# A change to a kernel

A Trainium2 kernel in raw Bass. Each change is traced through the code before it is run; then its result is given, and at the end why.

## The inputs

From the reference program:

~~~python
D_MODEL = 1024
BATCH = 1
SEQ = 512
DEPTH = 1
MIX_WIDTH = D_MODEL
A_HEADS = 4
A_DV = MIX_WIDTH // 2 // A_HEADS
A_DK = A_DV // 2
B_HEADS = 4
B_DV = MIX_WIDTH // 2 // B_HEADS
B_DK = B_DV // 2
A_QK = A_HEADS * A_DK
A_V = A_HEADS * A_DV
B_QK = B_HEADS * B_DK
B_V = B_HEADS * B_DV
GLA_RANK = 16
GLA_GATE_TEMP = 16.0
CONV_W = 3
D_FF = 2816
CHUNK = 64
EPS = 1e-6
IN_WIDTHS = (2 * A_QK, A_V, A_V, 4 * A_HEADS, B_QK, B_QK, B_V, B_V, 2 * GLA_RANK)
IN_COLS = 2 * A_QK + A_V + A_V + 4 * A_HEADS + B_QK + B_QK + B_V + B_V + 2 * GLA_RANK
DEPTH_2 = 2
N_EVEN = (DEPTH_2 + 1) // 2
N_ODD = DEPTH_2 // 2
MEM_LEN = 256
XA_HEADS = 4
XA_HEAD_DIM = D_MODEL // XA_HEADS
POOL_W = D_MODEL // 2
POOL_WINDOWS = (2, 4, 8, 16)
N_POOL_GROUPS = len(POOL_WINDOWS)
POOL_GROUP = POOL_W // N_POOL_GROUPS
CONV_W_2 = D_MODEL // 2
CONV_K = 31
MLA_HEADS = 16
QK_NOPE = 64
QK_ROPE = 32
V_HEAD = 64
Q_LORA = 384
KV_LORA = 256
ROPE_THETA = 10000.0
Q_BLOCK = 128
FFN_CONV_K = 3
NEG = -1e30
def setup_inputs(seed=0):
    out = dict(first_inputs(seed))
    for name, value in second_inputs(seed + 1).items():
        if name != "x":
            out[name + "_2"] = value
    return out
def setup_inputs(seed=0):
    import zlib
    import numpy as np
    out = dict(_drawn_inputs(seed))
    spreads = {}
    factors = {'mlstm_conv_b': 3.42,
     'gla_b': 8.0,
     'ffn_conv_b': 4.706,
     'norm_mix_g_2': 8.0,
     'norm_xa_g_2': 8.0,
     'norm_mem_g_2': 8.0,
     'norm_ffn_g_2': 8.0,
     'ffn_conv_b_2': 8.0,
     'pool_scale_2': 8.0,
     'conv_dw_b_2': 22.59,
     'conv_ln_g_2': 21.65,
     'conv_ln_b_2': 30.372,
     'mla_q_norm_g_2': 8.0,
     'mla_kv_norm_g_2': 8.0,
     'final_norm_g_2': 8.419}
    for name, (base, spread) in spreads.items():
        noise = np.random.default_rng([zlib.crc32(name.encode()), seed]).standard_normal(out[name].shape)
        drawn = base * np.exp(spread * noise) if base else spread * noise
        out[name] = __import__('jax').numpy.asarray(drawn.astype(out[name].dtype))
    for name, factor in factors.items():
        out[name] = (out[name] * factor).astype(out[name].dtype)
    return out
~~~

## The kernel

This version passes the check below. Parts that the changes do not touch are left out, as marked.

~~~python
import numpy as np
import concourse.bass as bass
from concourse import mybir
from contextlib import ExitStack
F32 = mybir.dt.float32
F32R = mybir.dt.float32r
I32 = mybir.dt.int32
ALU = mybir.AluOpType
ACT = mybir.ActivationFunctionType
AX = mybir.AxisListType
P = 128
S = 512
D = 1024
KD = D // P
NB = S // P
MEM = 256
# ... lines 17 to 19 left out
RING = 4
# ... lines 21 to 74 left out
SEQ = []
# ... lines 76 to 78 left out
    elif _n in ("a_v", "b_qk"):
# ... lines 80 to 91 left out
    elif _n in ("w_dq", "k_nope", "q_pe", "q_nope"):
# ... lines 93 to 95 left out
POS = {_key: _i for _i, _key in enumerate(SEQ)}
MEMORY = [POS[_n, _i] for _n in ("a_o", "b_r") for _i in range(4)]
GATES = len(MEMORY)
# ... lines 99 to 166 left out
TILE0, _at = {}, 0
for _n, _ in TILES:
    if _n not in TILE0:
        TILE0[_n] = _at
        _at += sum(len(_c) for _m, _c in TILES if _m == _n)
BANK, TURN, TILE_DONE = [0] * _at, [0] * _at, [None] * _at
# ... lines 173 to 182 left out
    elif _n in ("b_v", "q_pe") and _i < 3 or _n == "mla_v" and 4 <= _i < 7:
        _others += 1
        TILE_DONE[_t] = ("tile", _others)
    elif _n in ("a_v", "b_v", "q_pe"):
        TILE_DONE[_t] = ("unit", POS[_n, _count[_n] - 1] + 1)
    elif _n in ("mem_k0a", "mem_k0b"):
# ... lines 189 to 191 left out
    elif _n in _count:
# ... lines 193 to 197 left out
NORMS = ["mix_pre", "ffn_pre", "mem0", "mix2_0", "mem1", "xa0", "ffn2_0", "mix2_1", "xa1", "ffn2_1"]
# ... lines 199 to 208 left out
POSTS = {"post0": ("w_out", (("norm_b", 2), ("w_out", 6))), "post1": ("ff0_d2", (("ff0_d2", 2), ("ff0_d2", 5)))}
def key_tile(i):
    return TILE0["mem_k0a"] + i // 2 if i < 4 else TILE0["mem_k0b"] + i - 4
def program(nc, x_t, mem_t, positions, weights, pool_w, gla_w2, vecs, consts, masks, out):
    ctx = ExitStack()
    with ctx:
# ... lines 215 to 221 left out
        def sem(name):
            return ctx.enter_context(nc.semaphore(name))
        XT = at("XT", [P, KD, S])
        hn_at = place[0]
        hnH = at("hnH", [P, KD, S], F32R)
        hnL = at("hnL", [P, KD, S], F32R)
        act_at = place[0]
        actH = at("actH", [P, KD, S], F32R)
        actL = at("actL", [P, KD, S], F32R)
        mix_at = place[0]
        MIX = at("MIX", [P, KD, S])
# ... lines 233 to 244 left out
        ssq = at("ssq", [P, S])
        sq = at("sq", [P, 2, S])
# ... lines 247 to 257 left out
        Y = at("Y", [P, NB, 4, P], offset=o); o += 8256
# ... lines 259 to 263 left out
        decayed = (run0, run1)
        gateO = at("gateO", [P, 4, S], offset=o)
# ... lines 266 to 281 left out
        gateR = at("gateR", [P, 4, S], offset=mix_at)
        PM0 = at("PM0", [P, NB, S], offset=mix_at)
        PM = [PM0, PM1]
        fade1 = at("fade1", [P, 2, 2, S], offset=mix_at + 4 * KB2)
# ... lines 286 to 296 left out
        fades = at("fades", [P, 2, S], offset=o); o += 2 * KB2
# ... lines 298 to 356 left out
        def v(name, i=0):
            return VT[:, VEC[name] + i:VEC[name] + i + 1]
        def c(name, w=P):
            return CT[:, CONST[name]:CONST[name] + w]
        ident, ones, past, future = c("ident"), c("ones"), c("past"), c("future")
        upto, since, twice, neg_future = c("upto"), c("since"), c("twice"), c("neg_future")
        bank = [ctx.enter_context(nc.psum_tensor(f"bank{i}", [P, S], F32)) for i in range(8)]
# ... lines 364 to 367 left out
        tile_done = sem("tile_done")
# ... lines 369 to 374 left out
        hi_ready, hn_ready = sem("hi_ready"), sem("hn_ready")
        rstd_ready = sem("rstd_ready")
        v_step, a_step = sem("v_step"), sem("a_step")
        out_done = sem("out_done")
        named = {}
        def sig(name):
            if name not in named:
                named[name] = sem(name)
            return named[name]
        def tile_wait(eng, n):
            kind, count = TILE_DONE[n]
            eng.wait_ge(unit_done if kind == "unit" else tile_done, count)
        def gone_wait(eng, n):
            eng.wait_ge(evacuated[BANK[n]], TURN[n] + 1)
        def free(ins, n):
            ins.then_inc(evacuated[BANK[n]], 1)
        def psum(n):
            return bank[BANK[n]]
        def walk(t, rows, first, dims):
            a = t[rows, 0, 0:1]
            return bass.AP(a.tensor, a.offset + first, [list(a.ap[0])] + [d for d in dims if d[1] > 1])
# ... lines 396 to 408 left out
        NORM = {n: i for i, n in enumerate(NORMS)}
        WIDTH = {n: w for n, _, w in UNITS}
        COUNT = {n: k for n, k, _ in UNITS}
        LAST = {n: max(POS[n, i] for i in range(k)) + 1 for n, k, _ in UNITS}
        block = ctx.enter_context(nc.Block())
        runs = []
# ... lines 415 to 421 stand in the diff
        @block.sync
        def _(sp):
            def load(u, slot, w):
                sp.dma_start(raw[:, slot, 0:w], weights[u, :, 0:w]).then_inc(loaded[slot], 16)
            def exchange():
                for i in range(4):
                    gone_wait(sp, TILE0["a_qk"] + i)
                for pair in range(2):
                    for half in range(2):
                        sp.dma_start(qkO[64 - 64 * half:P - 64 * half, pair, :, :],
                                     qkA[64 * half:64 * half + 64, pair::2, :]).then_inc(sig("exchanged"), 16)
            for u0, n, w, kind, ahead in runs:
# ... lines 434 to 436 left out
                while i0 < n and (u0 + i0 < RING or (n - i0) % RING):
                    if u0 + i0 >= RING:
                        sp.wait_ge(split, u0 + i0 - RING + 1)
# ... lines 440 to 457 left out
        def _(pool):
# ... lines 459 to 462 left out
            def split_lead():
                pool.wait_ge(loaded[0], 16)
                src = raw[:, 0, 0:8 * 48].rearrange("p (k c) -> p k c", k=KD)
                hi, lo = (t[:, 0, 0:8 * 48].rearrange("p (k c) -> p k c", k=KD) for t in (wH, wL))
                parts = ((slice(0, 32), slice(16, 48)), (slice(32, 48), slice(0, 16)))
                for to, at_ in parts:
                    ins = nc.gpsimd.tensor_tensor(hi[:, :, to], src[:, :, at_],
                                                  nothing.unsqueeze(1).broadcast_to([P, KD, at_.stop - at_.start]), ALU.add)
                ins.then_inc(hi_split, 1)
                pool.wait_ge(hi_split, 1)
                for to, at_ in parts:
                    ins = nc.gpsimd.tensor_tensor(lo[:, :, to], src[:, :, at_], hi[:, :, to].bitcast(F32), ALU.subtract)
                ins.then_inc(split, 1)
            def split_unit(u, slot, turn, w):
# ... lines 477 to 480 left out
                nc.gpsimd.tensor_tensor(wL[:, slot, 0:w], raw[:, slot, 0:w], wH[:, slot, 0:w].bitcast(F32),
                                        ALU.subtract).then_inc(split, 1)
            def probabilities(h):
                for t, b, _, o in SCORE_AT:
                    probs = EM[:, h % 2, b, 0:(b + 1) * P]
                    if o != 2:
# ... lines 487 to 497 stand in the diff
                            slot = (u0 + j) % RING
                            pool.wait_ge(sig("memory_hi"), i * RING + (taken[0] + j + 1))
                            nc.gpsimd.tensor_tensor(wL[:, slot, 0:w], raw[:, slot, 0:w],
                                                    wH[:, slot, 0:w].bitcast(F32), ALU.subtract).then_inc(split, 1)
# ... lines 502 to 504 left out
                while i0 < n and (u0 + i0 < RING or (n - i0) % RING):
                    u = u0 + i0
# ... lines 507 to 520 left out
        def _(pe):
            mm = nc.tensor.matmul
            def claim(n):
                if TURN[n] > 0:
                    pe.wait_ge(evacuated[BANK[n]], TURN[n])
            def three(out_, aH, aL, bH, bL, first, last):
                mm(out_, aH, bH, start=first, stop=False)
                mm(out_, aH, bL, start=False, stop=False)
# ... lines 529 to 535 stand in the diff
                    if k == 0:
                        pe.wait_ge(split, u + 1)
                        claim(n)
                    cut = slice(k * P, k * P + P)
                    last = three(psum(n)[:, 0:cols], wH[:, u % RING, cut], wL[:, u % RING, cut],
                                 bH[:, k, :], bL[:, k, :], k == 0, k == kd - 1)
                    if k == kd - 1:
# ... lines 543 to 550 stand in the diff
                            part(i, k)
                    if at_ in after:
                        after[at_]()
            def project_natural(name, aH, aL, kd, blocks, tile0, u0, units, after={}):
                for i in range(units):
                    u = u0 + i
                    pe.wait_ge(split, u + 1)
                    ks = [k for k in (2 * i, 2 * i + 1) if k < kd]
# ... lines 559 to 570 left out
            def row_sums(n, norm, cols=S):
                pe.wait_ge(sq_used, SQ_END[norm])
                claim(n)
                mm(psum(n)[:, 0:cols], ones, ssq[:, 0:cols], start=True, stop=True).then_inc(tile_done, 1)
            def col_sums(n, norm, blocks=NB):
# ... lines 576 to 579 left out
                last.then_inc(tile_done, 1)
# ... lines 581 to 593 left out
            def feed_forward(f, norm):
                for t, chunks in enumerate(THIRDS):
                    if t == 0:
                        project(f"ff{f}_gu0", hnH, hnL, ready=lambda k: wait_hn(norm, k), lead=3 if f == 0 else 2,
                                after={3 if f == 0 else 1: lambda: row_sums(TILE0[f"row_sum_f{f}"], norm)})
                    else:
                        project(f"ff{f}_gu{t}", hnH, hnL)
                    project(f"ff{f}_d{t}", actH, actL, kd=chunks, lead=2,
                            after={3: lambda: row_sums(TILE0["mem_sums"], "mem", MEM)} if (f, t) == (0, 0) else {},
                            ready=lambda k: gone_wait(pe, TILE0[f"ff{f}_gu{t}"] + 2 * k + 1))
# ... lines 604 to 635 left out
            def cumulate():
# ... lines 637 to 640 left out
                for heads, tri in ((slice(0, 4), upto), (slice(4, 8), since)):
                    mm(sums[:, :, heads], tri, logf[:, :, heads], start=True, stop=False)
                    for apart in range(1, NB):
                        later, earlier = slice(apart, NB), slice(0, NB - apart)
                        to, src = (later, earlier) if heads.start == 0 else (earlier, later)
# ... lines 646 to 762 left out
            def turn_head(h):
# ... lines 764 to 768 left out
                last.then_inc(tile_done, 1)
            def head_sum(h):
# ... lines 771 to 773 left out
                mm(psum(n)[:, :], ones, sq[:, h % 2, :], start=True, stop=True).then_inc(tile_done, 1)
            for cc in range(2):
                for lev in range(10):
# ... lines 777 to 780 left out
                    elif lev > 1:
                        pe.wait_ge(sig("level_qk"), cc * 8 + lev - 1)
# ... lines 783 to 785 left out
                    for half in range(2 if lev == 9 else 1):
                        for hh in range(2):
                            claim(tile0 + (2 * hh + half if lev == 9 else hh))
                        for j in ((2 * half, 2 * half + 1) if lev == 9 else range(NB)):
                            for hh in range(2):
                                rows = slice(64 * hh, 64 * hh + 64)
                                n = tile0 + (2 * hh + half if lev == 9 else hh)
                                own = slice(j * P, j * P + P)
# ... lines 794 to 808 left out
                                if j == (2 * half + 1 if lev == 9 else NB - 1):
                                    last.then_inc(tile_done, 1)
                    if cc == 1 and lev in (1, 3, 5, 7):
                        turn_head(lev // 2)
                for hh in range(2):
# ... lines 814 to 824 left out
                    for j in range(NB):
                        to = slice(256, 512) if j < 2 else slice(0, 256)
                        last = mm(psum(n)[:, to], val[j], P2[:, hh, j, :], start=False, stop=(j == NB - 1))
                    last.then_inc(tile_done, 1)
            head_sum(0)
            head_sum(1)
            def mixed_ready(k):
                if k == 2:
                    head_sum(2)
                    head_sum(3)
                gone_wait(pe, TILE0["y_turn"] + k if k < 4 else TILE0["norm_b"] + k - 4)
# ... lines 836 to 844 stand in the diff
            post_sums("post1")
            for i in (1, 2, 3):
                memory_key(i)
            def cross_attention(l):
                norm = f"xa{l}"
                project(f"xq{l}", hnH, hnL, ready=lambda k: wait_hn(norm, k), lead=2,
                        after={1: lambda: row_sums(TILE0[f"row_sum_x{l}"], norm)})
                base = TILE0[f"xatt{l}"]
                def scores(h):
                    for pair in range(2):
# ... lines 855 to 862 left out
                        last.then_inc(tile_done, 1)
                def turn(h):
                    for pair in range(2):
# ... lines 866 to 872 left out
                        last.then_inc(tile_done, 1)
                def values(h):
                    gone_wait(pe, xtile(base, "t", h, 1))
                    for f in range(2):
# ... lines 877 to 881 left out
                        last.then_inc(tile_done, 1)
# ... lines 883 to 886 left out
                    if h > 0:
                        values(h - 1)
                turn(3)
# ... lines 890 to 896 stand in the diff
                n = TILE0["pool"] + g
                pe.wait_ge(sig("pooled"), g + 1)
                claim(n)
                mm(psum(n)[:, :], pwt[:, g, :], pooled[:, g, :], start=True, stop=True).then_inc(tile_done, 1)
            def memory_values(l, g, after={}):
                project_natural(f"mem_v{l}", memH[l], memL[l], KD, 2, TILE0[f"mem_v{l}"] + 2 * g,
                                POS[f"mem_v{l}", 4 * g], 4, after=after)
            def conv_mean():
# ... lines 905 to 909 left out
                mm(psum(n)[:, :], ones, ssq[:, :], start=False, stop=True).then_inc(tile_done, 1)
            def conv_variance():
# ... lines 912 to 916 left out
                last.then_inc(tile_done, 1)
# ... lines 918 to 921 left out
            project("mem_k1", memH[1], memL[1], cols=MEM, ready=lambda k: wait_hn("mem1", k), lead=2,
                    after={1: lambda: pool_group(1), 5: lambda: pool_group(2)})
# ... lines 924 to 1124 left out
        def _(act):
            step, nsq = [0], [0]
            run = nc.scalar.activation
            def link(ins):
                step[0] += 1
                ins.then_inc(a_step, 1)
                act.wait_ge(a_step, step[0])
# ... lines 1132 to 1154 left out
            def memory_high(i):
                u = MEMORY[i]
                act.wait_ge(loaded[u % RING], 16 * (u // RING + 1))
                act.wait_ge(unit_done, u - RING + 1)
                run(wH[:, u % RING, :], raw[:, u % RING, :], ACT.Copy).then_inc(sig("memory_hi"), 1)
# ... lines 1160 to 1207 left out
            def conv_middle(i):
                act.wait_ge(sig("qk_in"), i + 1)
                run(psum(TILE0["a_qk"] + i)[:, :], cpad[:, i % 2, 2:2 + S], ACT.Identity, bias=v("mconv_b", i),
                    scale=v("mconv_w", 3 * i + 1)).then_inc(sig("conv_mid"), 1)
# ... lines 1212 to 1231 left out
            free(run(guardC[:, :, :, :], psum(n)[:, 0:64].rearrange("p (d b h) -> p d b h", d=2, b=NB), ACT.Exp,
                     scale=-1.0), n)
            def first_values():
                act.wait_ge(sig("rcol_ready"), 1)
                for b in range(NB):
                    n = TILE0["a_v"] + b
                    tile_wait(act, n)
                    free(run(VA[:, b, :, 0:P], psum(n)[:, :].rearrange("p (h e) -> p h e", h=4), ACT.Copy,
                             scale=rcol[:, b:b + 1]), n)
            def decay(i):
# ... lines 1242 to 1246 left out
                for j in (range(NB - 1, -1, -1) if d == 0 else range(NB)):
                    diag = slice(j * P, j * P + P)
                    rest = slice(j * P + P, S) if d == 0 else slice(0, j * P)
                    own = aN[:, j, h + 4 * d:h + 4 * d + 1]
# ... lines 1251 to 1254 left out
            def first_fade(i):
                act.wait_ge(sig("log_a_made"), i + 1)
                run(fade1[:, 1 - i // 2, i % 2, :], zc[:, :], ACT.Exp, scale=1.0 / 16).then_inc(sig("first_fade"), 1)
# ... lines 1258 to 1267 left out
            for i in range(9):
# ... lines 1269 to 1274 left out
                elif i > 4:
# ... lines 1276 to 1282 left out
                    free(run(VB[:, i - 5, :], psum(n)[:, :], ACT.Copy, scale=rcol[:, i - 5:i - 4]), n)
            def key_copies(cc):
                gone_wait(act, TILE0["b_qk"] + 2 + cc)
                tile_wait(act, TILE0["nd7"] + 1 if cc else TILE0["s3"] + 3)
                run(decayed[cc][:, ::3, :], qkB[:, 1, cc, :].unsqueeze(1).broadcast_to([P, 2, S]), ACT.Copy)\
                    .then_inc(sig("keys_copied"), 1)
            def key_mix(cc, lev):
                h = 2 ** (lev - 1)
                act.wait_ge(sig("keys_wide"), cc * 8 + lev - 1)
# ... lines 1292 to 1298 stand in the diff
            for cc in range(2):
                for lev in range(1, 10):
                    if 2 <= lev <= 7:
# ... lines 1302 to 1307 stand in the diff
                        for h in (2 * lev - 4, 2 * lev - 3):
                            gone_wait(act, TILE0[f"nd{2 * h + 1}"])
                            gone_wait(act, TILE0[f"nd{2 * h + 1}"] + 1)
                            for b in range(NB):
                                run(sq[:, h % 2, b * P:b * P + P], Y[:, b, h, :], ACT.Square, accum_out=ysq[:, 4 * h + b:4 * h + b + 1])\
# ... lines 1313 to 1322 left out
                    if cc == 1 and lev in (3, 5, 7, 9):
                        h = (lev - 3) // 2
                        act.wait_ge(sig("head_out"), h + 1)
                        run(actH[:, h, :], psum(TILE0["y_turn"] + h)[:, :], ACT.Copy).then_inc(sig("y_hi"), 1)
# ... lines 1327 to 1338 left out
                for i in range(4):
                    gone_wait(act, TILE0[("a_o", "b_r")[cc]] + i)
                    gate = (gateO, gateR)[cc]
                    run(gate[:, i, :], gate[:, i, :], (ACT.Sigmoid, ACT.Silu)[cc]).then_inc(sig("gate_act"), 1)
# ... lines 1343 to 1347 left out
            def head_root(h):
# ... lines 1349 to 1351 left out
                run(psum(n)[:, :], psum(n)[:, :], ACT.Exp, scale=-0.5).then_inc(sig("head_root"), 1)
            def head_high(h):
                act.wait_ge(sig("head_out"), 4 + h + 1)
                run(actH[:, 4 + h, :], psum(TILE0["norm_b"] + h)[:, :], ACT.Copy).then_inc(sig("y_hi"), 1)
# ... lines 1356 to 1363 left out
            head_root(2)
            head_high(1)
            head_root(3)
# ... lines 1367 to 1372 stand in the diff
                n, first = TILE0[post], KD * list(POSTS).index(post)
                nc.scalar.preload_act_table_set("natural_log_exp_and_others")
                tile_wait(act, n)
                free(run(psum(n)[:, :], psum(n)[:, :], ACT.Ln, bias=v("eps"), scale=1.0 / D), n)
                gone_wait(act, n)
                run(psum(n)[:, :], psum(n)[:, :], ACT.Exp, scale=-0.5).then_inc(rstd_ready, 1)
                def new_square(c_):
                    act.wait_ge(sig("x_copied_back"), first + c_ + 1)
                    square(XT[:, c_, :], dst=MIX[:, c_, :])
                for c_ in range(KD):
# ... lines 1383 to 1392 stand in the diff
                post_chunk(n, m)
            post_norm("post0", "ffn_pre")
            act.dma_start(memT[:, :, :], mem_t.rearrange("(k p) m -> p k m", p=P)).then_inc(mem_in, 16)
            act.dma_start(posI[:, :], positions).then_inc(mem_in, 16)
# ... lines 1397 to 1407 stand in the diff
                n = TILE0["mem_k1"] + i if l else key_tile(i)
                tile_wait(act, n)
                if l == 0 and i < 4:
                    free(run(KT[0][:, 2 * (i // 2):2 * (i // 2) + 2, :],
                             psum(n)[:, :].rearrange("p (t m) -> p t m", t=2), ACT.Copy), n)
                else:
                    free(run(KT[l][:, i, :], psum(n)[:, 0:MEM], ACT.Copy), n)
            def memory_values(l, half):
# ... lines 1416 to 1419 left out
            def pool_take(g):
                n = TILE0["pool"] + g
                tile_wait(act, n)
                run(actH[:, g, :], psum(n)[:, :], ACT.Copy, scale=v("pool_scale", g)).then_inc(sig("pool_hi"), 1)
            def window_input(g):
                gone_wait(act, TILE0["pc_in"] + g)
# ... lines 1426 to 1429 left out
                run(window_bank(g)[:, :], upad[:, g, PADU:], ACT.Copy).then_inc(sig("window_copied"), 1)
            def window_copy(g, i):
                act.wait_ge(sig("windows"), SUM_COUNT[g, i - 1])
                run(win[g % 2][:, PADU:], window_bank(g)[:, :], ACT.Copy).then_inc(sig("window_copied"), 1)
            for i in (0, 2):
                memory_key(0, i)
            for c_ in range(4):
                act.wait_ge(sig("gate_scaled"), c_ + 1)
                n = TILE0["pc_in"] + 8 + c_
                if c_ >= 2:
                    gone_wait(act, TILE0["pc_in"] + 4 + c_ - 2)
# ... lines 1441 to 1445 left out
            for i in range(28):
# ... lines 1447 to 1454 left out
                if i == 6:
                    act.wait_ge(sig("conv31"), 2 * CONV_K)
                    act.wait_ge(unit_done, LAST["pc_in"])
# ... lines 1458 to 1475 left out
            run(meanb[:, :], psum(n)[:, :], ACT.Copy, scale=1.0 / S).then_inc(sig("mean_copied"), 1)
# ... lines 1477 to 1484 left out
            run(psum(n)[:, :], lnb[:, :], ACT.Exp, scale=-0.5).then_inc(sig("ln_root"), 1)
            run(rstd[:, :], lnb[:, :], ACT.Exp, scale=-0.5).then_inc(rstd_ready, 1)
# ... lines 1487 to 1656 left out
        def _(dve):
            step, nsq, nhn, nroot, nconv, posts = [0], [0], [0], [0], [0], [0]
            tt, ts, stt = nc.vector.tensor_tensor, nc.vector.tensor_scalar, nc.vector.scalar_tensor_tensor
            def link(ins):
                step[0] += 1
                ins.then_inc(v_step, 1)
                dve.wait_ge(v_step, step[0])
            def add_squares(first, cols=S, src=None):
                dve.wait_ge(sq_ready, nsq[0] + 1)
                s_ = sq[:, nsq[0] % 2, 0:cols] if src is None else src
                if first:
                    ins = nc.vector.tensor_copy(ssq[:, 0:cols], s_)
                else:
                    ins = tt(ssq[:, 0:cols], ssq[:, 0:cols], s_, ALU.add)
                ins.then_inc(sq_used, 1)
                nsq[0] += 1
                dve.wait_ge(sq_used, nsq[0])
            def low(dst, src, gain, hi):
                dve.wait_ge(hi_ready, nhn[0] + 1)
                stt(dst, src, gain, hi.bitcast(F32), ALU.mult, ALU.subtract).then_inc(hn_ready, 1)
# ... lines 1677 to 1684 left out
            def scaled(dst, n, rows=slice(0, P)):
                tile_wait(dve, n)
                free(tt(dst, psum(n)[rows, :], rstd[rows, :], ALU.mult), n)
            def convolve(pad, acc, left, right, w, q):
# ... lines 1689 to 1691 left out
                stt(acc, pad[:, right:right + S], v(w, 3 * q + 2), acc, ALU.mult, ALU.add).then_inc(sig("conv_done"), 1)
# ... lines 1693 to 1701 left out
            def feed_forward(f, next_norm):
# ... lines 1703 to 1707 left out
                for t, chunks in enumerate(THIRDS):
# ... lines 1709 to 1722 left out
                    for m in range(KD):
# ... lines 1724 to 1739 left out
                        if t == 2 and m > 0:
                            norm_chunk(next_norm, m - 1)
                if f == 0:
                    post_squares("ff0_d2", KD - 1)
                else:
                    norm_chunk(next_norm, KD - 1)
# ... lines 1746 to 1751 stand in the diff
                else:
                    free(tt(ssq[:, :], psum(n)[:, :], ssq[:, :], ALU.add), n)
                gone_wait(dve, n)
            def post_norm(post, gain, next_norm):
                first = KD * list(POSTS).index(post)
                root = psum(TILE0[post])[:, :]
                root_wait()
                for name, m in POSTS[post][1]:
# ... lines 1760 to 1770 stand in the diff
                    stt(fresh, fresh, v(gain, c_), XT[:, c_, :], ALU.mult, ALU.add).then_inc(sig("x_new"), 1)
                    if c_ > 0:
                        new_low(c_ - 1)
                new_low(KD - 1)
                for c_ in range(KD):
                    add_squares(c_ == 0, src=MIX[:, c_, :])
            for s_ in range(2):
                link(nc.vector.memset(cpad[:, s_, 0:2], 0.0))
# ... lines 1779 to 1784 left out
            for c_ in range(KD):
                dve.wait_ge(sq_ready, nsq[0] + 1)
                if c_ == 0:
                    ins = nc.vector.tensor_copy(bank[5][:, :], sq[:, 0, :])
                else:
                    ins = tt(bank[5][:, :] if c_ < KD - 1 else ssq[:, :], bank[5][:, :], sq[:, c_ % 2, :], ALU.add)
                ins.then_inc(sq_used, 1)
# ... lines 1792 to 1834 left out
            def weights(i):
                h, d = i // 2, i % 2
                gone_wait(dve, TILE0[f"max{i}"])
                for j in range(NB):
                    n = TILE0[f"s{h}"] + j
                    tile_wait(dve, n)
                    cols = slice(j * P, S) if d == 0 else slice(0, j * P + P)
# ... lines 1842 to 1846 left out
            def output_m(i):
# ... lines 1848 to 1851 left out
                for g in range(2):
                    tile_wait(dve, n + g)
                    ins = tt(dnm[:, d, 2 * g:2 * g + 2], sums(g), guardC[:, d, 2 * g:2 * g + 2, h + 4 * d], ALU.max)
                link(ins)
                for g in range(2):
                    own = dnm[:, d, 2 * g:2 * g + 2]
                    ins = stt(own, sums(g), -1.0, own, ALU.mult, ALU.max)
                link(ins)
                link(nc.vector.reciprocal(dni[:, d, :], dnm[:, d, :]))
                for b in range(NB):
                    src = psum(n + b // 2)[:, (b % 2) * (P + 1):(b % 2) * (P + 1) + P]
                    own = dni[:, d, b:b + 1]
                    if d == 0:
                        ins = ts(Y[:, b, h, :], src, own, None, ALU.mult)
                    else:
                        ins = stt(Y[:, b, h, :], src, own, Y[:, b, h, :], ALU.mult, ALU.add)
                    if b % 2:
                        free(ins, n + b // 2)
# ... lines 1870 to 1875 stand in the diff
                   ALU.mult).then_inc(sig("level_one"), 1)
            mask_max(0)
            for i in range(9):
                if i < 8:
                    weights(i)
                if i < 7:
# ... lines 1882 to 1887 stand in the diff
                    log_gate(i - 1)
                if i < 4:
                    n = TILE0["b_qk"] + i
                    tile_wait(dve, n)
                    free(stt(qkB[:, i // 2, i % 2, :], psum(n)[:, :], 0.125 if i < 2 else 1.0, rstd[:, :], ALU.mult,
# ... lines 1893 to 1922 stand in the diff
                    for hh in range(2):
                        n = TILE0[f"lev{cc}_{lev}"] + hh
                        tile_wait(dve, n)
                        src = psum(n)[:, :].rearrange("p (b t) -> p b t", b=NB)
                        if lev == 0:
                            free(tt(Pd[:, hh, :, :], src, twice.unsqueeze(1).broadcast_to([P, NB, P]), ALU.mult), n)
                        elif lev < 8:
                            gone_wait(dve, TILE0[f"lev{cc}_{lev - 1}"] + hh)
                            free(nc.vector.copy_predicated(
# ... lines 1932 to 1958 stand in the diff
                free(tt(actL[:, 4 + h, :], psum(n)[:, :], actH[:, 4 + h, :].bitcast(F32), ALU.subtract), n)
            for h in range(4):
                n = TILE0["norm_b"] + h
                dve.wait_ge(sig("head_root"), h + 1)
                dve.wait_ge(sig("gate_act"), 4 + h + 1)
                link(stt(psum(n)[:, :], YB[:, h, :], v("gnorm", h), psum(n)[:, :], ALU.mult, ALU.mult))
                tt(psum(n)[:, :], psum(n)[:, :], gateR[:, h, :], ALU.mult).then_inc(sig("head_out"), 1)
# ... lines 1966 to 1982 left out
            def glu_value(c_):
# ... lines 1984 to 1986 left out
                gone_wait(dve, TILE0["pc_in"] + 8 + c_)
# ... lines 1988 to 1992 left out
            def window_sum(g, i):
                shift = 2 ** i
                src = upad[:, g, :] if i == 0 else win[g % 2][:, :]
                to = window_bank(g)[:, :]
                dve.wait_ge(sig("window_copied"), COPY_COUNT[g, i])
                tt(to, to, src[:, PADU - shift:PADU + S - shift], ALU.add).then_inc(sig("windows"), 1)
            def window_mean(g):
# ... lines 2000 to 2005 left out
                tt(pooled[:, g, 0:16], to[:, 0:16], upad[:, g, PADU:PADU + 16], ALU.subtract).then_inc(sig("pooled"), 1)
            def tap(c_, k):
# ... lines 2008 to 2010 left out
                if k == 0:
                    dve.wait_ge(evacuated[BANK[n]], TURN[n])
                    ins = ts(psum(n)[:, :], glp[:, c_, 0:S], w, v("dw_b", c_), ALU.mult, ALU.add)
                else:
                    dve.wait_ge(sig("conv31"), count - 1)
                    ins = stt(psum(n)[:, :], glp[:, c_, k:k + S], w, psum(n)[:, :], ALU.mult, ALU.add)
                ins.then_inc(sig("conv31"), 1)
# ... lines 2018 to 2036 left out
            dve.wait_ge(unit_done, LAST["pc_in"])
# ... lines 2038 to 2055 left out
            for c_ in range(4):
                if c_ < 2:
                    ins = stt(cvb[:, c_, :], psum(TILE0["ln_mean"])[:, :], -1.0 / S, cvb[:, c_, :], ALU.mult, ALU.add)
# ... lines 2059 to 2264 left out
    a_qk, a_v, a_o, gates, b_q, b_k, b_v, b_r, b_lr = np.split(w_in, np.cumsum(widths)[:-1], axis=1)
# ... lines 2266 to 2311 left out
    cols = {
        "mix_pre": a["norm_mix_pre"][0], "mix_post": a["norm_mix_post"][0], "ffn_pre": a["norm_ffn_pre"][0],
        "ffn_post": a["norm_ffn_post"][0], "mix2_0": a["norm_mix_g_2"][0], "mix2_1": a["norm_mix_g_2"][1],
        "xa0": a["norm_xa_g_2"][0], "xa1": a["norm_xa_g_2"][1], "mem0": a["norm_mem_g_2"][0],
        "mem1": a["norm_mem_g_2"][1], "ffn2_0": a["norm_ffn_g_2"][0], "ffn2_1": a["norm_ffn_g_2"][1],
        "final": a["final_norm_g_2"], "mconv_b": a["mlstm_conv_b"][0], "mnorm": a["mlstm_norm"][0],
# ... lines 2318 to 2375 left out
~~~

## The check

Each version is built for the chip and then run in the instruction-level simulator with its race detector on. The run must end, and the outputs must be finite and agree with the reference within bounds. A version can fail by a data race, a semaphore race, a deadlock, NaN or inf, wrong values, a read of memory that it has not written, or a refusal by the build. The simulator fills memory that was never written with NaN and refuses most reads of bytes that still belong to an earlier tile.

## Change 1, to the kernel above

~~~diff
--- before.py
+++ after.py
@@ -415,7 +415,7 @@
         for u, (n, i) in enumerate(SEQ):
             w, ahead = WIDTH[n], UNIT0[n] + i - u
             kind = "memory" if u in MEMORY else ""
-            if runs and runs[-1][2:] == [w, kind, ahead] and u != POS["mla_o", 2]:
+            if runs and runs[-1][2:] == [w, kind, ahead] and u not in (POS["mla_o", 2], POS["ff0_gu0", RING]):
                 runs[-1][1] += 1
             else:
                 runs.append([u, 1, w, kind, ahead])
@@ -487,11 +487,20 @@
                         pool.wait_ge(sig("m_inverse"), 3 * h + t + 1)
                     nc.gpsimd.tensor_tensor(probs, probs, mst[:, h % 2, 8 + o:9 + o].broadcast_to([P, (b + 1) * P]),
                                             ALU.mult).then_inc(sig("m_probs"), 1)
+            def odd_low(c_):
+                pool.wait_ge(hi_ready, KD * NORM["ffn_pre"] + c_ + 1)
+                pool.wait_ge(sig("x_copied_back"), c_ + 1)
+                pool.wait_ge(hn_ready, KD * NORM["ffn_pre"] + c_)
+                nc.gpsimd.tensor_tensor(hnL[:, c_, :], MIX[:, c_, :], hnH[:, c_, :].bitcast(F32),
+                                        ALU.subtract).then_inc(hn_ready, 1)
             for u0, n, w, kind, _ in runs:
                 i0 = 0
                 if u0 == POS["mla_o", 2]:
                     for h in range(MLA_HEADS):
                         probabilities(h)
+                if u0 == POS["ff0_gu0", RING]:
+                    for c_ in range(1, KD, 2):
+                        odd_low(c_)
                 if kind == "memory":
                     with pool.Fori(0, n // RING) as i:
                         for j in range(RING):
@@ -529,7 +538,7 @@
                 return mm(out_, aL, bH, start=False, stop=last)
             def wait_hn(norm, k):
                 pe.wait_ge(hn_ready, KD * NORM[norm] + k + 1)
-            def project(name, bH, bL, kd=KD, cols=S, ready=None, after={}, lead=0, order=None):
+            def project(name, bH, bL, kd=KD, cols=S, ready=None, after={}, lead=0, order=None, late=0):
                 order = range(COUNT[name]) if order is None else order
                 def part(i, k):
                     u, n = POS[name, i], TILE0[name] + i
@@ -543,8 +552,11 @@
                         last.then_inc(unit_done, 1)
                 for k in range(kd if lead else 0):
                     ready(k)
-                    for i in order[:lead]:
+                    for i in order[:lead - 1 if k < late else lead]:
                         part(i, k)
+                    if k == late - 1:
+                        for k_ in range(late):
+                            part(order[lead - 1], k_)
                 for at_, i in enumerate(order):
                     if at_ >= lead:
                         for k in range(kd):
@@ -836,9 +848,11 @@
             project("w_out", actH, actL, ready=mixed_ready, lead=3)
             def post_sums(post):
                 n = TILE0[post]
-                gone_wait(pe, TILE0[POSTS[post][0]] + KD - 1)
+                gone_wait(pe, TILE0[POSTS[post][0]] + KD - 2)
                 claim(n)
-                mm(psum(n)[:, :], ones, ssq[:, :], start=True, stop=True).then_inc(tile_done, 1)
+                mm(psum(n)[:, :], ones, ssq[:, :], start=True, stop=False)
+                pe.wait_ge(sig("post_sq"), KD * (list(POSTS).index(post) + 1))
+                mm(psum(n)[:, :], ones, sq[:, 0, :], start=False, stop=True).then_inc(tile_done, 1)
             post_sums("post0")
             feed_forward(0, "ffn_pre")
             memory_key(0)
@@ -890,7 +904,7 @@
                 values(2)
                 values(3)
                 project(f"xo{l}", actH, actL, ready=lambda k: gone_wait(pe, xtile(base, "o", k // 2, k % 2)), lead=2)
-            project("pc_in", hnH, hnL, ready=lambda k: wait_hn("mix2_0", k), lead=3,
+            project("pc_in", hnH, hnL, ready=lambda k: wait_hn("mix2_0", k), lead=3, late=3,
                     order=[4, 8, 5, 9, 6, 10, 7, 11, 0, 1, 2, 3],
                     after={3: lambda: row_sums(TILE0["row_sum3"], "mix2_0")})
             def pool_group(g):
@@ -1292,7 +1306,17 @@
                 mixed = walk(decayed[cc], slice(0, P), 0, [[2 * h, S // (2 * h)], [3 * S + h, 2], [1, h]])
                 run(keyM[:, lev % 2, :].rearrange("p (n two h) -> p n two h", two=2, h=h), mixed, ACT.Copy)\
                     .then_inc(sig("keys_mixed"), 1)
+            def fade_copies(cc):
+                act.wait_ge(sig("fades"), cc + 1)
+                if cc:
+                    act.wait_ge(sig("level_qk"), 8)
+                else:
+                    gone_wait(act, TILE0["nd7"])
+                for i, part in enumerate((slice(0, 256), slice(256, S - 4))):
+                    run(bank[4 + i][:, :].rearrange("p (d n) -> p d n", d=2)[:, :, 0:part.stop - part.start],
+                        fades[:, :, part], ACT.Copy).then_inc(sig("fades_in"), 1)
             key_copies(0)
+            fade_copies(0)
             memory_high(2)
             memory_high(3)
             key_copies(1)
@@ -1302,6 +1326,8 @@
                         key_mix(cc, lev)
                     if cc == 0 and lev in (4, 6, 8) or (cc, lev) == (1, 2):
                         memory_high(4 + (lev // 2 - 2 if cc == 0 else 3))
+                    if (cc, lev) == (0, 9):
+                        fade_copies(1)
                     if cc == 0 and lev in (2, 3):
                         if lev == 3:
                             act.wait_ge(sig("y_sums"), 8)
@@ -1367,6 +1393,10 @@
             head_high(2)
             head_high(3)
             def post_chunk(n, m):
+                if m == KD - 1:
+                    run(sq[:, 0, :], psum(n)[:, :], ACT.Square).then_inc(sig("post_sq"), 1)
+                    free(run(MIX[:, m, :], psum(n)[:, :], ACT.Copy), n)
+                    return
                 run(MIX[:, m, :], psum(n)[:, :], ACT.Copy).then_inc(sig("post_copied"), 1)
                 run(psum(n)[:, :], psum(n)[:, :], ACT.Square).then_inc(sig("post_sq"), 1)
             def post_norm(post, next_norm):
@@ -1383,10 +1413,15 @@
                     act.wait_ge(sig("x_new"), first + c_ + 1)
                     fresh = fresh_bank(post, c_)
                     high(hnH[:, c_, :], fresh, v(next_norm, c_))
+                    if first == 0 and c_ % 2:
+                        run(MIX[:, c_, :], fresh, ACT.Copy, scale=v(next_norm, c_))
                     run(XT[:, c_, :], fresh, ACT.Copy).then_inc(sig("x_copied_back"), 1)
-                    if c_ > 0:
+                    if first and c_ > 0:
                         new_square(c_ - 1)
-                new_square(KD - 1)
+                for c_ in range(0 if first == 0 else KD - 1, KD):
+                    if first == 0 and c_ % 2:
+                        act.wait_ge(hn_ready, KD * NORM[next_norm] + c_ + 1)
+                    new_square(c_)
             for m in range(KD):
                 n = TILE0["w_out"] + m
                 tile_wait(act, n)
@@ -1397,11 +1432,10 @@
             act.dma_start(pwt[:, :, :], pool_w.rearrange("g c d -> c g d")).then_inc(mem_in, 16)
             feed_forward(0)
             for m in range(KD):
-                if 4 <= m < 7:
+                if m >= 4:
                     memory_high(GATES + m - 4)
                 act.wait_ge(sig("post_sum"), m + 1)
                 post_chunk(TILE0["ff0_d2"] + m, m)
-            memory_high(GATES + 3)
             post_norm("post1", "mix2_0")
             row_root(TILE0["row_sum3"])
             def memory_key(l, i):
@@ -1746,6 +1780,8 @@
             def post_squares(name, m):
                 n = TILE0[name] + m
                 posts[0] += 1
+                if m == KD - 1:
+                    return
                 dve.wait_ge(sig("post_sq"), posts[0])
                 if m == 0:
                     free(nc.vector.tensor_copy(ssq[:, :], psum(n)[:, :]), n)
@@ -1760,11 +1796,18 @@
                     gone_wait(dve, TILE0[name] + m)
                 def new_low(c_):
                     dve.wait_ge(sig("x_copied_back"), first + c_ + 1)
+                    if post == "post0" and c_ % 2:
+                        nhn[0] += 1
+                        return
+                    dve.wait_ge(hn_ready, nhn[0])
                     low(hnL[:, c_, :], fresh_bank(post, c_), v(next_norm, c_), hnH[:, c_, :])
                 for c_ in range(KD):
                     fresh = fresh_bank(post, c_)
-                    dve.wait_ge(sig("post_copied"), first + c_ + 1)
-                    if c_ > 1:
+                    if c_ < KD - 1:
+                        dve.wait_ge(sig("post_copied"), (KD - 1) * (first // KD) + c_ + 1)
+                    else:
+                        gone_wait(dve, TILE0[POSTS[post][0]] + c_)
+                    if c_ > 1 and not (post == "post0" and c_ % 2):
                         dve.wait_ge(hn_ready, nhn[0])
                     tt(fresh, MIX[:, c_, :], root, ALU.mult).then_inc(sig("post_scaled"), 1)
                     dve.wait_ge(sig("post_scaled"), first + c_ + 1)
@@ -1870,6 +1913,17 @@
             def log_gate(i):
                 dve.wait_ge(sig("softplus_a"), i + 1)
                 stt(zc[:, :], zb[:, :], 0.0, zc[:, :], ALU.min, ALU.subtract).then_inc(sig("log_a_made"), 1)
+            def fade_at(lev):
+                return S - 2 * (S >> lev - 1)
+            def next_fade(cc, lev):
+                src = fade1[:, :, cc, :] if lev == 1 else fades[:, :, fade_at(lev):fade_at(lev) + (S >> lev - 1)]
+                two = src.rearrange("p d (n two) -> p d n two", two=2)
+                ins = tt(fades[:, :, fade_at(lev + 1):fade_at(lev + 1) + (S >> lev)], two[:, :, :, 0], two[:, :, :, 1],
+                         ALU.mult)
+                if lev < 7:
+                    link(ins)
+                else:
+                    ins.then_inc(sig("fades"), 1)
             def level_one(cc):
                 dve.wait_ge(sig("first_fade"), 4)
                 tt(decayed[cc][:, 1:3, :], qkB[:, 0, cc, :].unsqueeze(1).broadcast_to([P, 2, S]), fade1[:, :, cc, :],
@@ -1882,6 +1936,10 @@
                     mask_max(i + 1)
                 if i == 8:
                     level_one(0)
+                if i == 7:
+                    dve.wait_ge(sig("first_fade"), 4)
+                    for lev in range(1, 8):
+                        next_fade(0, lev)
                 if i >= 1:
                     output_m(i - 1)
                 if 1 <= i <= 4:
@@ -1893,30 +1951,28 @@
                              ALU.mult), n)
             dve.wait_ge(sig("level_masks"), 16)
             for cc in range(2):
-                def faded(lev):
-                    if lev == 1:
-                        return fade1[:, :, cc, :]
-                    return fades[:, :, S - 2 * (S >> lev - 1):S - (S >> lev - 1)]
                 def level_widen(lev):
-                    half, every = 2 ** (lev - 1), slice(0, P)
+                    half = 2 ** (lev - 1)
                     for hh in range(2):
                         tile_wait(dve, TILE0[f"lev{cc}_{lev}"] + hh)
                     if lev == 1:
                         dve.wait_ge(sig("keys_copied"), cc + 1)
+                    elif lev == 2:
+                        dve.wait_ge(sig("fades_in"), 2 * cc + 2)
+                    if lev == 1:
+                        by, apart = fade1[:, :, cc, :], 2 * S
                     else:
-                        dve.wait_ge(sig("fades"), cc * 7 + lev - 1)
-                    src = faded(lev)
-                    def widen(first, across, fade, apart):
-                        own = walk(decayed[cc], every, first, [[2 * half, S // (2 * half)], [across + half, 2], [1, half]])
-                        a = src[:, fade, 1:2]
-                        by = bass.AP(a.tensor, a.offset, [list(a.ap[0]), [2, S // (2 * half)], [apart * src.ap[1][0] - 1, 2]]
-                                     + ([[0, half]] if half > 1 else []))
-                        return tt(own, own, by, ALU.mult)
-                    widen(0, 3 * S, 1, -1).then_inc(sig("keys_wide"), 1)
+                        at_ = fade_at(lev) % 256
+                        by = bank[4 if lev == 2 else 5][:, :].rearrange("p (d n) -> p d n", d=2)[:, :, at_:]
+                        apart = 256
+                    def widen(first, across, d, other):
+                        dims, n = [[2 * half, S // (2 * half)], [across + half, 2], [1, half]], S // (2 * half)
+                        own, a = walk(decayed[cc], slice(0, P), first, dims), by[:, d, 1:2]
+                        factor = bass.AP(a.tensor, a.offset, [list(a.ap[0]), [2, n], [(other - d) * apart - 1, 2]]
+                                         + ([[0, half]] if half > 1 else []))
+                        return tt(own, own, factor, ALU.mult)
+                    widen(0, 3 * S, 1, 0).then_inc(sig("keys_wide"), 1)
                     widen(S, S, 0, 1).then_inc(sig("level_qk"), 1)
-                    if lev < 8:
-                        two = src.rearrange("p d (n two) -> p d n two", two=2)
-                        tt(faded(lev + 1), two[:, :, :, 0], two[:, :, :, 1], ALU.mult).then_inc(sig("fades"), 1)
                 def level_take(lev):
                     if cc > 0 and lev == 0:
                         tile_wait(dve, TILE0["o0"] + 1)
@@ -1932,27 +1988,26 @@
                                 Pd[:, hh, :, :], MASK[:, lev - 1, :].unsqueeze(1).broadcast_to([P, NB, P]), src), n)
                 level_take(0)
                 for lev in range(1, 10):
-                    if lev in (3, 5, 7, 9):
-                        i = (lev - 3) // 2
-                        scaled((gateO, gateR)[cc][:, i, :], TILE0[("a_o", "b_r")[cc]] + i)
+                    h = (lev - 2) // 2
+                    if lev % 2 == 0:
+                        scaled((gateO, gateR)[cc][:, h, :], TILE0[("a_o", "b_r")[cc]] + h)
+                    n = TILE0["y_turn"] + h
+                    if cc == 1 and lev % 2 == 0:
+                        tile_wait(dve, n)
+                        dve.wait_ge(sig("gate_act"), h + 1)
+                        stt(psum(n)[:, :], psum(n)[:, :], v("mnorm", h), gateO[:, h, :], ALU.mult, ALU.mult)\
+                            .then_inc(sig("head_out"), 1)
+                    elif cc == 1 and lev > 1:
+                        dve.wait_ge(sig("y_hi"), h + 1)
+                        free(tt(actL[:, h, :], psum(n)[:, :], actH[:, h, :].bitcast(F32), ALU.subtract), n)
                     if lev < 9:
                         level_widen(lev)
                     if lev < 8:
                         level_take(lev)
+                    if cc == 0 and lev < 8:
+                        next_fade(1, lev)
                     if (cc, lev) == (0, 9):
                         level_one(1)
-                    if cc == 1 and lev in (2, 4, 6, 8):
-                        h = lev // 2 - 1
-                        n = TILE0["y_turn"] + h
-                        tile_wait(dve, n)
-                        dve.wait_ge(sig("gate_act"), h + 1)
-                        stt(psum(n)[:, :], psum(n)[:, :], v("mnorm", h), gateO[:, h, :], ALU.mult, ALU.mult)\
-                            .then_inc(sig("head_out"), 1)
-                    if cc == 1 and lev in (3, 5, 7, 9):
-                        h = (lev - 3) // 2
-                        n = TILE0["y_turn"] + h
-                        dve.wait_ge(sig("y_hi"), h + 1)
-                        free(tt(actL[:, h, :], psum(n)[:, :], actH[:, h, :].bitcast(F32), ALU.subtract), n)
             def head_low(h):
                 n = TILE0["norm_b"] + h
                 dve.wait_ge(sig("y_hi"), 4 + h + 1)
~~~

### Trace

1. Hunks in order.
   - `runs` also splits at `ff0_gu0` unit 4.
   - Pool gains `odd_low`, writing odd chunks of `hnL` from `MIX`.
   - `project` gains `late`. `post_sums` adds a second matmul on `sq[:, 0, :]`. `pc_in` uses `late=3`.
   - ACT gains `fade_copies`: `fades` to `bank[4]` and `bank[5]`, semaphore `fades_in`.
   - `post_chunk` treats chunk 7 apart, and `post_norm` writes odd `MIX` chunks and moves the squares. `memory_high(GATES + 3)` moves.
   - DVE `post_squares`, `new_low` and the `post_copied` counts change.
   - DVE gains `next_fade`, called for `cc` 0 at `i == 7` and for `cc` 1 inside the `cc == 0` level loop. `level_widen` reads its factors from PSUM. The gate and head work moves to other levels.

2. Does the `runs` split starve PE? It falls after units 0 to 3 of `ff0_gu0`. `lead=3` needs only units 0 to 2 while the `hnL` chunks arrive, and their splits precede `odd_low` on Pool. Unit 4 is split after chunk 7 is low. PE can pass its lead phase, so no cycle appears.

3. `odd_low`: `NORM["ffn_pre"]` is 1.
   - For c_=1 it waits `hi_ready` 10, `x_copied_back` 2 and `hn_ready` 9. DVE's even chunk 0 gives 9, Pool gives 10, and DVE for chunk 2 waits 10. The last, c_=7, waits 15 and gives 16.
   - ACT writes the gained `MIX` chunk before the XT copy that increments `x_copied_back`. The later square over `MIX` waits `KD + c_ + 1`, which is 10 for c_=1, so Pool has read it. The operands are all SBUF, which GPSIMD may read.

4. Can DVE overwrite a `fresh` bank that is still being read? `new_low(c_)` waits `x_copied_back` even for odd chunks, and Pool reads no PSUM. For c_=3 the loop has already run `new_low(1)`, after ACT's last read of chunk 1. The even chunks keep the `hn_ready` wait. The definition of `fresh_bank` is left out; with alternating banks this closes.

5. Post sums: chunks 0 to 6 increment `post_copied`, seven per post, which matches `(KD - 1) * (first // KD) + c_ + 1`.
   - Chunk 7 squares into `sq[:, 0, :]`, then copies and frees its bank; DVE uses `gone_wait` there.
   - PE waits for chunk 6's release, then `post_sq` 8 or 16. The two matmuls form one group, `start=True` then `stop=True`, so the total holds all eight squares.
   - For `post0`, the older reader of `sq[:, 0, :]` is `head_sum(2)`, issued on PE before the last `w_out` tile that ACT waits on.

6. `late=3` with `lead=3`: k=0 and 1 run two parts; k=2 runs two, then the third unit at k 0, 1, 2. From k=3 all three run. Each (unit, k) pair occurs once, with `start` first and the last k closing the unit. That is complete.

7. Fade layout: `fade_at(2)` = 0, `fade_at(3)` = 256, `fade_at(4)` = 384, `fade_at(8)` = 504 with width 4, ending at 508. `fade_copies` puts 0:256 in bank 4 and 256:508 in bank 5. `fade_at(lev) % 256` gives 0 for level 2, 0 for level 3, 128 for level 4 and 248 for level 8. The partner offset 256 is the other direction. Addresses and values agree.

8. Who holds `fades` during the first copy? DVE at `i == 7` runs `next_fade(0, 1..7)`; the last increments `fades` to 1. ACT runs `key_copies(0)`, then waits `fades` 1 and `gone_wait(act, TILE0["nd7"])`, then reads `fades[:, :, 0:256]` and `fades[:, :, 256:508]`, making `fades_in` 2.
   DVE meanwhile leaves its loop and enters `cc == 0`. At lev=1 it runs `level_widen(1)`, `level_take(1)`, then `if cc == 0 and lev < 8: next_fade(1, lev)`. That `tt` writes `fades[:, :, 0:256]`, the very bytes ACT's first copy reads.

9. Question: does anything order that read before this write? The only DVE wait on `fades_in` is `elif lev == 2: dve.wait_ge(sig("fades_in"), 2 * cc + 2)`, reached one level later. At lev=1 DVE waits `keys_copied` 1, which ACT increments in `key_copies(0)`, before `fade_copies(0)`. Its other waits are on the `lev0_0` and `lev0_1` tiles and on DVE's own releases.

10. Could PE carry an indirect order? ACT's next signals after the copies are `memory_high(2)` and `memory_high(3)`, for `a_o` units 2 and 3. PE would have to use one of these before `lev0_1`. PE's placement of `a_o` is left out. The printed consumers take `a_o` one at a time at levels 2, 4, 6, 8, and `memory_high(4)`, which needs only `a_o` 0 finished, stands at ACT level 4. That fits PE spreading the units over the levels, so no printed chain orders the copy first. `level_masks` has no visible tie to this ACT copy either. Engines run independently, by the Trainium skill's architecture page, so elapsed time is no protection.

11. For the second copy, ACT waits `fades` 2 and `level_qk` 8. DVE's cc=1 level 2 waits `fades_in` 4, and no `fades` write follows. Bank reuse there is ordered after `level_widen(8)` has read bank 5. The exposed side is the first handover alone.

12. Moved head work: at cc=1 lev=2 DVE gates head 0, ACT copies it at lev 3, and DVE subtracts at lev 3; the last head is 3 at levels 8 and 9. `b_r` 3 at level 8 needs `memory_high(7)`, issued by ACT at (1, 2). The added `nd7` wait ahead of `memory_high(2)` could close a cycle only if PE needed `a_o` 2 before finishing `nd7`; the left-out PE lines would decide that, and step 10's placement speaks against it.

13. Ranking: the `fades` overwrite of steps 8 to 10 recurs on every run and is met in the first level loop; the possible cycle of step 12 lacks support. The forecast is a write-after-read race between ACT's `fade_copies(0)` and DVE's `next_fade(1, 1)`, with the remaining doubt in the PE lines left out.

Verdict before the run: it fails with a data race (chance of passing: 24 in 100).

### Result

The version failed with a data race.

~~~text
RaceCondition: Single-core race (core 0)
WRITE(fades_109) without proper synchronization with prior op READ(fades_109) which is Activation instruction #131, but this WRITE is only synchronized with Activation instructions through #130.
Prior Instruction I-12237 : ACT Activation wait:S[evacuated5]>=10 out=[dt.float32@bank4_set:[[512, 128], [1, 512]]] in=[dt.float32@fades_109_set:[[1024, 128], [512, 2], [1, 256]], 0, 1, 0] func=ActivationFunctionType.Copy  update:S[fades_in]++1
Current Instruction I-14333 : DVE TensorTensor out=[dt.float32@fades_109_set:[[1024, 128], [512, 2], [1, 256]]] in=[dt.float32@fade1_98_set+512:[[2048, 128], [1024, 2], [2, 256]], dt.float32@fade1_98_set+513:[[2048, 128], [1024, 2], [2, 256]]] op=AluOpType.mult  update:S[v_step]++1
~~~

## Trying a fix

Steps 8 and 9 found this fault: Activation #131 is the first copy of `fade_copies(0)`, into `bank4`, and I-14333 is `next_fade(1, 1)`. DVE needs `fades_in` 2 before that first overwrite; the wait at level 2 comes one write too late.

~~~diff
--- before.py
+++ after.py
@@ -2006,4 +2006,6 @@
                         level_take(lev)
                     if cc == 0 and lev < 8:
+                        if lev == 1:
+                            dve.wait_ge(sig("fades_in"), 2)
                         next_fade(1, lev)
                     if (cc, lev) == (0, 9):
~~~

Count 2 covers both copies, so every later `next_fade(1, lev)` write follows the reads of `fades`. ACT reaches count 2 from `fades` 1 and the `nd7` release, both signalled before DVE's level loop, so the earlier wait should close no cycle. Counts 3 and 4 still follow `fades` 2. The risk is a fault hidden later, in the moved gate work or in the post norms, whose surrounding lines are partly left out. Chance of passing: 80 in 100.

The patched version passed the check.

The run confirms that the wait removes the race and that the moved gate work and post norms meet no fault that this check finds; it was not run on a chip. The patch cures the fault: both copies have read `fades` before the refill. It gives up the overlap of the copies with that refill and with the `scaled` call at level 2, which stands before the wait there. No hunk was tested alone.

## Why change 1 failed

The rule that decides comes from the message: a write needs a wait chain that covers the other engine's earlier read. Before the change DVE both read and wrote `fades`, with its own `fades` wait between levels. On a chip the engines synchronize only through semaphores, as the Trainium skill's architecture page says, so a late ACT copy would hand `cc` 0 the fades of `cc` 1.

The trace in hindsight. The forecast was right, and steps 8 and 9 decided it. Step 1 is wrong in two details that the forecast did not use: only the `scaled` gate work moves to other levels, while the head work at `cc == 1` keeps its levels and moves ahead of `level_widen`; and `level_widen(1)` still reads its factors from `fade1` in SBUF, so only levels 2 to 8 read PSUM. Step 10 rested partly on left-out PE lines and on an inferred placement of the `a_o` units; the message settles it. Step 4 assumed alternating `fresh_bank` banks, and step 12 judged the possible `nd7` cycle without the PE lines. The patched version leaves both places unchanged and passed, so neither is a fault that the check finds.

To carry over. When a buffer is refilled for the next pass while another engine copies out the present one, look for a wait, or a chain of waits, that orders the copy before the first write over the bytes it reads, not only before the first use of the copied data.
